# A change to a kernel

A Trainium2 kernel in Tile. Each change is traced through the code before it is run; then its result is given, and at the end why.

## The inputs

From the reference program:

~~~python
D_MODEL = 2048
BATCH = 1
SEQ = 256
DEPTH = 1
GRID_W = 64
GM_GROUPS = 8
GM_HEAD = 128
GM_WIDTH = GM_GROUPS * GM_HEAD
CHUNK = 128
NA_HEADS = 16
NA_HEAD_DIM = 64
NA_WIDTH = NA_HEADS * NA_HEAD_DIM
NA_KR = 8
NA_KC = 16
N_BRANCH = 2
IN_COLS = 2 * GM_WIDTH + 3 * NA_WIDTH + N_BRANCH * D_MODEL
D_FF = 5504
CONV_W = 3
RMS_EPS = 1e-6
LN_EPS = 1e-5
NEG_INF = -1e30
kernel_name = "hybrid_gmlp_natten_convffn_encoder"
_drawn_inputs = setup_inputs
def setup_inputs(seed: int = 0) -> dict:
    key = jax.random.key(seed)
    ks = jax.random.split(key, 17)
    f32 = jnp.float32
    n = lambda k, s: jax.random.normal(k, s, f32)
    return {
        "x": n(ks[0], (BATCH, SEQ, D_MODEL)),
        "norm_mix": 1.0 + 0.1 * n(ks[1], (DEPTH, D_MODEL)),
        "w_in": n(ks[2], (DEPTH, D_MODEL, IN_COLS)) * D_MODEL ** -0.5,
        "gm_ln_g": 1.0 + 0.1 * n(ks[3], (DEPTH, GM_WIDTH)),
        "gm_ln_b": 0.01 * n(ks[4], (DEPTH, GM_WIDTH)),
        "gm_w_s": n(ks[5], (DEPTH, GM_GROUPS, CHUNK, CHUNK)) * CHUNK ** -0.5,
        "gm_b_s": 1.0 + 0.1 * n(ks[6], (DEPTH, GM_GROUPS, CHUNK)),
        "na_rpb": 0.5 * n(ks[7], (DEPTH, NA_HEADS, 2 * NA_KR - 1, 2 * NA_KC - 1)),
        "w_branch": n(ks[8], (DEPTH, GM_WIDTH + NA_WIDTH, D_MODEL)) * GM_WIDTH ** -0.5,
        "w_out": n(ks[9], (DEPTH, D_MODEL, D_MODEL)) * D_MODEL ** -0.5,
        "norm_ffn": 1.0 + 0.1 * n(ks[10], (DEPTH, D_MODEL)),
        "w_up": n(ks[11], (DEPTH, D_MODEL, 2 * D_FF)) * D_MODEL ** -0.5,
        "conv_k": n(ks[12], (DEPTH, CONV_W, 2 * D_FF)) * CONV_W ** -0.5,
        "conv_b": 0.01 * n(ks[13], (DEPTH, 2 * D_FF)),
        "w_down": n(ks[14], (DEPTH, D_FF, D_MODEL)) * D_FF ** -0.5,
        "norm_final": 1.0 + 0.1 * n(ks[15], (D_MODEL,)),
    }
def setup_inputs(seed=0):
    import zlib
    import numpy as np
    out = dict(_drawn_inputs(seed))
    spreads = {}
    factors = {'gm_ln_b': 8.0, 'conv_b': 8.0}
    for name, (base, spread) in spreads.items():
        noise = np.random.default_rng([zlib.crc32(name.encode()), seed]).standard_normal(out[name].shape)
        drawn = base * np.exp(spread * noise) if base else spread * noise
        out[name] = __import__('jax').numpy.asarray(drawn.astype(out[name].dtype))
    for name, factor in factors.items():
        out[name] = (out[name] * factor).astype(out[name].dtype)
    return out
~~~

## The kernel

This version passes the check below. Parts that the changes do not touch are left out, as marked.

~~~python
from contextlib import ExitStack
import concourse.bass as bass
import concourse.tile as tile
from concourse import mybir
from concourse._compat import with_exitstack
from concourse.masks import make_identity
F32 = mybir.dt.float32
F32R = mybir.dt.float32r
AF = mybir.ActivationFunctionType
OP = mybir.AluOpType
AX = mybir.AxisListType
PSUM = bass.MemoryType.PSUM
T = 256
D = 2048
NT = T // 128
KD = D // 128
GMW = 1024
GMG = 8
HEADS = 16
NAW = 1024
DFF = 5504
NF = DFF // 128
IN_COLS = 2 * GMW + 3 * NAW + 2 * D
U0, V0, Q0, K0, VA0, GA0, GB0 = 0, 1024, 2048, 3072, 4096, 5120, 7168
RPB_R, RPB_C = 15, 31
NEG = -1e30
ROWS = T // 64
NBLK = 4
WIN = 32
WIN0 = (0, 8, 24, 32)
UNION = 40
HPG = 4
RUN = (ROWS - 1) * RPB_C + WIN
RMS_EPS = 1e-6
LN_EPS = 1e-5
# ... lines 36 to 57 stand in the diff
def trunk_kernel(ctx, tc, x, x_t, vecs, w_in, ln_g, ln_b, w_st, b_s, rpb, w_branch, w_out, w_up, w_down,
                 norm_final, out):
    nc = tc.nc
    ctx.enter_context(tc.manual_schedule())
    def pool(name, side="left", bufs=1, space=None):
        kw = {} if space is None else {"space": space}
        st = ExitStack()
        p = st.enter_context(tc.tile_pool(name=name, bufs=bufs, side=side, reuse_waits="tile", **kw))
        return p, st
    def keep(name, side="left", bufs=1, space=None):
        p, st = pool(name, side, bufs, space)
        ctx.push(st)
        return p
    psum = keep("psum", bufs=8, space=PSUM)
    const = keep("const")
    wpool = keep("weights")
    tmp = keep("tmp")
    hpool = keep("hT")
    ypool, y_st = pool("yT", "right")
    junk = tmp.tile([128, 512], F32, name="junk")
    def bank():
        return psum.tile([128, 512], F32, name="bank")
    pieces = []
    def plan(src, row0, nk, blocks):
        first = len(pieces)
        for k in range(0, nk, 2):
            pieces.append((src, row0 + k * 128, min(2, nk - k), blocks, 128 * src.shape[-1]))
        return first
    def plan_wide(src, row0, order, c0):
        first = len(pieces)
        for k in order:
            pieces.append((src, row0 + k * 128, 2, (c0, 512, 1, 0), 512))
        return first
# ... lines 91 to 94 left out
    def load_to(n):
        while n_loaded[0] < min(n, len(pieces)):
# ... lines 97 to 101 left out
            src, r0, kn, (c0, cn, nb, cs), step = pieces[i]
            w = wpool.tile([128, 2, 512], F32, name="wraw", bufs=LOAD_AHEAD)
            ld = src.shape[-1]
            if i == 0:
                for k in range(kn):
                    nc.sync.dma_start(w[:, k, :cn], src[r0:r0 + 128, c0 + k * step:c0 + k * step + cn])
            elif nb == 1:
                nc.sync.dma_start(
                    w[:, :kn, :cn],
                    bass.AP(tensor=src.tensor, offset=src.offset + r0 * ld + c0,
                            ap=[[ld, 128], [step, kn], [1, cn]]))
            else:
                for b in range(nb):
                    nc.sync.dma_start(
                        w[:, :kn, b * cn:(b + 1) * cn],
                        bass.AP(tensor=src.tensor, offset=src.offset + r0 * ld + c0 + b * cs,
# ... lines 118 to 121 left out
    def split_to(n):
        while n_split[0] < min(n, len(pieces)):
            i = n_split[0]
            n_split[0] += 1
            src, r0, kn, (c0, cn, nb, cs), step = pieces[i]
            w = raw.pop(i)
# ... lines 128 to 147 left out
    def at(i, f):
        tasks.setdefault(i, []).append(f)
    cur = [0]
    def run_tasks(i):
        while tasks.get(i):
            tasks[i].pop(0)()
    def begin(i):
        cur[0] = i
# ... lines 156 to 162 left out
    def natural(src, row0, nk, c0, cn, acts, done):
        n0 = plan(src, row0, nk, (c0, cn, 1, 0))
        return ("nat", n0, nk, cn, acts, done)
    def stationary(src, row0, nk, c0, cn, nb, cs, acts, done):
        n0 = plan(src, row0, nk, (c0, cn, nb, cs))
        return ("ws", n0, nk, cn * nb, acts, done)
    def spread_products(g, ps, i, h, l):
        kind, n0, nk, m, acts, done = g
        k0 = 2 * (i - n0)
        def high(k):
            for b, p in enumerate(ps):
                nc.tensor.matmul(p, h[:, k - k0, b * 128:(b + 1) * 128], acts(k), start=k == 0, stop=k == nk - 1)
        def low(k):
            for b, p in enumerate(ps):
                nc.tensor.matmul(p[:, :T], l[:, k - k0, b * 128:(b + 1) * 128], acts(k)[:, 0, :],
                                 start=False, stop=False)
        last = k0 + 2 >= nk
# ... lines 180 to 183 left out
        if len(lows) == 4 or last:
            while lows:
                lows.pop(0)()
        if last:
            high(nk - 1)
    def products(g, ps, i, b, h, l):
        kind, n0, nk, m, acts, done = g
        k0 = 2 * (i - n0)
        for kk in range(min(2, nk - k0)):
            k = k0 + kk
            a = acts(k)
            st, sp = k == 0, k == nk - 1
# ... lines 196 to 198 left out
            nc.tensor.matmul(p, xh, h[:, kk, :m], start=st, stop=False)
            nc.tensor.matmul(p, xl, h[:, kk, :m], start=False, stop=False)
            nc.tensor.matmul(p, xh, l[:, kk, :m], start=False, stop=sp)
    lows = []
    def run_group(g, by_block=0):
        kind, n0, nk, m, acts, done = g
        nblk = NT if kind == "nat" else m // 128
        n1 = n0 + (nk + 1) // 2
        ps = None
        for i in range(n0, n1 - by_block):
            begin(i)
            h, l = split_t.pop(i)
            if ps is None:
                ps = [bank() for _ in range(nblk)]
            if kind == "ws":
                spread_products(g, ps, i, h, l)
                continue
            for b in range(nblk):
                products(g, ps, i, b, h, l)
        if not by_block:
            done(ps, n1)
            return
        for b in range(nblk):
            for i in range(n1 - by_block, n1):
                if b == 0:
# ... lines 224 to 230 stand in the diff
            i = n0 + 2 * q
            own = odd if odd and n % 2 else split_room or room
            whole[i] = whole[i + 1] = None
            units[i], units[i + 1] = 1, 2
            b = boxes[q] = {}
            if stored:
                b["acts"] = {}
# ... lines 238 to 246 stand in the diff
        at(j, lambda: act_sums_split(box, room, name))
    def triple(p, x, h, l, st, sp):
        xh, xl = x
        nc.tensor.matmul(p, xh, h, start=st, stop=False)
        nc.tensor.matmul(p, xl, h, start=False, stop=False)
        nc.tensor.matmul(p, xh, l, start=False, stop=sp)
    def act_blocks(w, a11, a21, a12, a22):
        s3, n1, p2, s4 = (w[:, n * 128:(n + 1) * 128] for n in range(4))
        nc.vector.tensor_sub(s3, a11, a21)
        nc.vector.tensor_sub(n1, a22, a21)
        nc.vector.tensor_add(p2, n1, a11)
        nc.vector.tensor_sub(s4, a12, p2)
    def act_sums(a, box, room, early):
        w = room("f", F32)
        f = w[:, 0].rearrange("p (k t) -> p k t", k=2)
        if early:
            for kk in range(2):
                nc.scalar.activation(f[:, kk], xr[:, 2 * a + kk], AF.Copy, scale=gmix[:, 2 * a + kk:2 * a + kk + 1])
        else:
            nc.vector.tensor_add(f, a[:, :, 0, :].bitcast(F32), a[:, :, 1, :].bitcast(F32))
        act_blocks(w[:, 1], *(f[:, k, t * 128:(t + 1) * 128] for k in range(2) for t in range(2)))
        box["w"] = w
    def act_sums_split(box, room, name):
        w = box.pop("w")
# ... lines 271 to 277 stand in the diff
        r0, r1 = whole.pop(i), whole.pop(i + 1)
        t13, t24 = room("t13", F32), room("t24", F32)
        nc.vector.tensor_add(t13[:, 0], r0[:, 0], r0[:, 1])
        nc.vector.tensor_add(t24[:, 1], t13[:, 0], r1[:, 1])
        nc.vector.tensor_add(t13[:, 1], r0[:, 1], r1[:, 1])
        nc.vector.tensor_add(t24[:, 0], r1[:, 0], t24[:, 1])
        box["w"] = (t13, t24)
    def weight_sums_split(box, room):
        u = []
        for name, t in zip(("13", "24"), box.pop("w")):
            h, l = room("h" + name, F32R), room("l" + name, F32R)
            nc.scalar.activation(h, t, AF.Copy)
            nc.vector.tensor_sub(l, t, h.bitcast(F32))
            u.append((h, l))
        box["t"] = {1: [x[:, 0] for x in u[0]], 3: [x[:, 1] for x in u[0]],
                    2: [x[:, 1] for x in u[1]], 4: [x[:, 0] for x in u[1]]}
    def run_wide(g, tail=0):
# ... lines 295 to 306 stand in the diff
            if C is None:
                c = [bank() for _ in range(4)]
                C = [c[:2], c[2:]]
            if q not in quads:
                for t, c in ((0, 0), (0, 1), (1, 0), (1, 1)) if i > 1 else ((0, 0), (1, 0), (0, 1), (1, 1)):
                    plain(i, t, c)
                split_t.pop(i)
                continue
            st, sp = q == quads[0], q == quads[-1]
            k, k1 = order[2 * q:2 * q + 2]
            if r == 0:
                if st:
# ... lines 319 to 326 stand in the diff
            S, W = boxes[q]["acts"]["s"], boxes[q]["t"]
# ... lines 328 to 334 stand in the diff
            done[1](C, n1)
            return
        for t in range(NT):
            for c in range(2):
                for i in range(n1 - tail, n1):
                    if t == 0 and c == 0:
                        begin(i)
                    plain(i, t, c)
                done[1](C, t, c)
    def finish_tasks():
        i = cur[0] + 1
        while any(tasks.values()):
            run_tasks(i)
            i += 1
    ident = const.tile([128, 128], F32)
    make_identity(nc, ident)
    xin, xin_st = pool("xin")
    xs = xin.tile([128, NT, D], F32)
    xall = xin.tile([128, KD + KD * T], F32, name="xr")
    gmix, xr = xall[:, :KD], xall[:, KD:].rearrange("p (k t) -> p k t", t=T)
    def load_x(c0, n):
        nc.sync.dma_start(xs[:, :, c0:c0 + n],
                          bass.AP(tensor=x.tensor, offset=x.offset + c0, ap=[[D, 128], [128 * D, NT], [1, n]]))
# ... lines 358 to 363 stand in the diff
    load_xt(1, 1, nc.scalar)
    def load_late():
        nc.sync.dma_start(gffn, vecs[:, :KD])
        nc.sync.dma_start(ck.rearrange("p a b -> p (a b)"), vecs[:, KD:])
    def load_ws():
        nc.sync.dma_start(gm_pool["wsT"], w_st)
    one = const.tile([128, 1], F32)
    nc.vector.memset(one, 1.0)
    def sqrt_ready():
        nc.scalar.activation(one, one, AF.Sqrt)
    sqrt_ready()
    wake = bank()
    def keep_awake(n):
        for _ in range(n):
            nc.tensor.transpose(wake[:, :128], ident, ident)
    keep_awake(WAKE)
    def root(name, ssum, n, eps):
        a, r, s = (const.tile([128, ssum.shape[-1]], F32, name=f"{name}_{c}") for c in "ars")
        nc.vector.tensor_scalar(a, ssum, 1.0 / n, float(eps), op0=OP.mult, op1=OP.add)
        nc.scalar.activation(s, a, AF.Sqrt)
        return a, r, s
    def rstd(name, ssum, n, eps):
        return inverse(*root(name, ssum, n, eps))
    def inverse(a, r, s):
# ... lines 388 to 390 left out
        nc.vector.tensor_scalar(s, s, -0.5, 1.5, op0=OP.mult, op1=OP.add)
        nc.vector.tensor_mul(r, r, s)
        return r
    def bcast_cols(r):
        rb = const.tile([128, T], F32, name="rb")
# ... lines 396 to 411 left out
    def split_plain(p, dst):
        nc.scalar.activation(dst[:, 0, :], p, AF.Copy)
        nc.vector.tensor_sub(dst[:, 1, :], p, dst[:, 0, :].bitcast(F32))
# ... lines 415 to 421 left out
    x_pairs = [pair_of[hpool, f"h{c}"] for c in range(KD // 2)]
# ... lines 423 to 432 left out
    yT = []
    first_rooms = ("t13", "t24", "h13", "h24", "l13", "l24", "s0", "s1", "s2")
    def first_room(name, dt):
        return ypool.tile([128, 2, 512], dt, name=f"y{first_rooms.index('t13' if name == 'f' else name)}")
    def open_y():
        for k in range(KD // 2):
            yT.extend(new_pair(ypool, f"y{k}"))
# ... lines 440 to 442 left out
    gm_pool = {}
# ... lines 444 to 455 left out
    def ev_v_sums(P, i):
        def go():
            v = gm_pool["v"] = [gm_pool["p"].tile([128, GMW], F32, name=f"vg{t}") for t in range(NT)]
            gm_pool["v4"] = [[v[t][:, c * 512:(c + 1) * 512] for c in range(2)] for t in range(NT)]
            post_sums(P, gm_pool["v4"], junk)
        at(i + 1, go)
    def ev_v(ps, i):
        add_sums(ps, gm_pool["v4"])
        su = gm_pool["sum"] = const.tile([128, NT], F32, name="vsum")
        def gelu(t):
            v = gm_pool["v"][t]
# ... lines 467 to 470 left out
    def ln_stats():
        i = cur[0]
        nm = const.tile([128, NT], F32, name="nmu")
        s2 = const.tile([128, NT], F32, name="vs2")
        s4 = const.tile([128, NT, 2], F32, name="vs4")
        nr = const.tile([128, NT], F32, name="nmr")
        su = gm_pool["sum"]
        nc.vector.tensor_scalar(nm, su, -1.0 / GMW, None, op0=OP.mult)
        box = {}
        def squares(t):
            for c in range(2):
                nc.scalar.activation(junk, gm_pool["v"][t][:, c * 512:(c + 1) * 512], AF.Square,
                                     bias=nm[:, t:t + 1], accum_out=s4[:, t, c:c + 1])
        def scale():
            nc.vector.tensor_add(s2, s4[:, :, 0], s4[:, :, 1])
            box["r"] = rstd("ln", s2, GMW, LN_EPS)
            nc.vector.tensor_mul(nr, nm, box["r"])
        def normal(t):
            v = gm_pool["v"][t]
            nc.scalar.activation(v, v, AF.Identity, scale=box["r"][:, t:t + 1], bias=nr[:, t:t + 1])
        def affine(t):
            v = gm_pool["v"][t]
            nc.vector.tensor_mul(v, v, gm_pool["g"])
            nc.vector.tensor_add(v, v, gm_pool["b"])
# ... lines 495 to 500 left out
    def ev_u(j):
        def done(ps, i):
            G = gm_pool["p"]
            if j == 0:
                gm_pool["u"] = [G.tile([128, T], F32, name=f"u{b}") for b in range(8)]
            us = combine(ps)
            for b in range(4):
                nc.vector.tensor_mul(us[b], us[b], st1["rb"])
            def act():
                for b in range(4):
                    nc.scalar.activation(gm_pool["u"][j * 4 + b], us[b], AF.Gelu_apprx_tanh)
            at(i + 1, act)
            for b in range(4):
                at(i + 3 + b, lambda g=j * 4 + b: mix(g))
        return done
    def combine(ps):
        outs = []
        bs = []
        for p in ps:
            t = tmp.tile([128, T], F32, name="tb", bufs=3)
            nc.scalar.activation(t, p[:, T:], AF.Copy)
            a = tmp.tile([128, T], F32, name="ta", bufs=6)
            nc.vector.tensor_add(a, p[:, :T], t)
            outs.append(a)
        return outs
    def mix(g):
        p = bank()
        for t in range(NT):
            nc.tensor.matmul(p[:, t * 128:(t + 1) * 128], gm_pool["v"][t][:, g * 128:(g + 1) * 128],
                             gm_pool["wsT"][:, g, :], start=True, stop=True)
        y = gm_pool["p"].tile([128, T], F32, name="ya", bufs=1)
# ... lines 532 to 538 stand in the diff
            va = at_pool["va"] = [first_room(n, F32) for n in ("t13", "t24")]
            at_pool["va4"] = [[v[:, c] for c in range(2)] for v in va]
            post_sums(P, at_pool["va4"], junk)
        at(i + 1, go)
    def ev_va(ps, i):
        add_sums(ps, at_pool["va4"])
        va = at_pool["va"]
        def scale():
            for t in range(NT):
                nc.scalar.activation(va[t], va[t], AF.Copy, scale=st1["r"][:, t:t + 1])
        def windows(r):
            for b in range(NBLK):
                c0 = (r % 2) * 64 + WIN0[b]
                nc.gpsimd.dma_start(at_pool["v"][r * WIN:(r + 1) * WIN, b, :],
                                    va[r // 2][c0:c0 + WIN].rearrange("p a b -> p (a b)"))
        at(i + 1, scale)
        for r in range(ROWS):
            at(i + 2 + r // 2, lambda r=r: windows(r))
        at(i + 4, open_y)
    def in_blocks(t):
        return t.rearrange("p (r b c) -> p b c r", r=ROWS, b=NBLK)[:, :, ::-1, ::-1]
    def packed(t):
        return t.rearrange("p (b c r) -> p b c r", b=NBLK, r=ROWS)
    def ev_qk(j):
        def done(ps, i):
            a = combine(ps)
            rows_of = (slice(0, 64), slice(64, 128))
            def spread(b):
                A = at_pool["p"]
# ... lines 568 to 572 left out
                for s in range(2):
                    own, oth = rows_of[s], rows_of[1 - s]
                    qs = A.tile([128, T], F32R, name=f"qs{s}")
                    ks = A.tile([128, T], F32R, name=f"ks{s}")
                    nc.scalar.activation(packed(qs[own]), in_blocks(q[own]), AF.Copy)
                    nc.scalar.activation(ks[own], k[own], AF.Copy)
                    nc.scalar.activation(ks[oth], k[own], AF.Copy)
                    nc.vector.tensor_sub(packed(qs[oth]), in_blocks(q[own]), packed(qs[own]).bitcast(F32))
                    nc.vector.tensor_sub(KL[s][own], k[own], ks[own].bitcast(F32))
                    Q.append(qs)
# ... lines 583 to 587 left out
        return done
    def bias_start(i, g):
        A = at_pool["p"]
        runs = []
        def load(b, r):
# ... lines 593 to 595 left out
            nc.gpsimd.dma_start(
                runs[t][half * 64 + r:half * 64 + 64:ROWS, :, :RUN],
                bass.AP(tensor=rpb.tensor,
                        offset=rpb.offset + (g * HPG * RPB_R + ROWS + r) * RPB_C + WIN0[b] - 16 * b,
                        ap=[[1, 16], [RPB_R * RPB_C, HPG], [1, RUN]]))
        def keep_window(b):
            t, half = divmod(b, 2)
            own = slice(half * 64, (half + 1) * 64)
            bias = at_pool["bias", g][own, t]
# ... lines 605 to 609 left out
            def select(dst, src, n, side):
                sign, base, k0, k1 = side
                nc.gpsimd.affine_select(out=dst[:, :, k0:k1], in_=src[:, :, k0:k1] if src is dst else src,
                                        pattern=[[0, n], [4 * sign, k1 - k0]], compare_op=OP.is_ge, fill=NEG,
                                        base=base + 4 * sign * k0, channel_multiplier=sign)
            for h in range(HPG):
                run = runs[t][own, h]
                select(bias[:, h].rearrange("p (i k) -> p i k", k=WIN),
                       bass.AP(tensor=run.tensor, offset=run.offset, ap=[run.ap[0], [RPB_C, ROWS], [1, WIN]]),
# ... lines 619 to 623 left out
                at_pool["bias", g] = A.tile([128, NT, HPG, 128], F32, name="bias")
# ... lines 625 to 630 left out
    def attend(hp, i):
        A = at_pool["p"]
        box = {}
        def scores():
            Q, K, KL = at_pool.pop(("qk", hp))
            pp = [bank() for _ in range(2)]
            for s in range(2):
                for t in range(NT):
                    o = pp[s][:, t * ROWS * UNION:(t + 1) * ROWS * UNION].rearrange("p (r c) -> p r c", r=ROWS)
                    c, k0 = slice(t * 128, (t + 1) * 128), WIN0[2 * t]
                    for n, k in enumerate((K[s], KL[s])):
# ... lines 642 to 645 left out
            for s in range(2):
                for half in range(2):
                    own = slice(half * 64, (half + 1) * 64)
                    v = pp[s][own, :NT * ROWS * UNION].rearrange("p (t r c) -> p t r c", t=NT, c=UNION)
                    nc.vector.scalar_tensor_tensor(
                        sc[own, s].rearrange("p t (r c) -> p t r c", c=WIN), v[:, :, :, half * 8:half * 8 + WIN], 0.125,
                        bias[own, :, (2 * hp + s) % HPG].rearrange("p t (r c) -> p t r c", c=WIN),
                        op0=OP.mult, op1=OP.add)
            mx = const.tile([128, 2, NT], F32, name="mx", bufs=2)
            sm = const.tile([128, 2, NT], F32, name="sm", bufs=2)
            nc.vector.tensor_reduce(mx, sc, axis=AX.X, op=OP.max, negate=True)
            box.update(p=sc, mx=mx, sm=sm)
            if hp % 2 and hp < HEADS // 2 - 1:
                bias_start(cur[0] + 1, hp // 2 + 1)
        def soft():
            sc, mx, sm = box["p"], box["mx"], box["sm"]
# ... lines 662 to 666 left out
        def weigh():
            sc, sm = box["p"], box["sm"]
# ... lines 669 to 671 left out
        def turn():
            sc = box["p"]
# ... lines 674 to 680 left out
            box["pT"] = pT
        def apply():
            pT = box["pT"]
# ... lines 684 to 690 left out
            at_pool["done"] = at_pool.get("done", 0) + 1
            y = yT[GMG + hp]
# ... lines 693 to 699 left out
    mg = {}
    def gate_tile(br):
        mg["t", br] = mg["p"].tile([128, NT, 1024], F32, name=f"g{br}")
    def ev_gate(br, j):
        def done(ps, i):
            if j == 0:
                gate_tile(br)
            g = mg[br, j] = mg["t", br][:, :, j * 512:(j + 1) * 512]
            for t in range(NT):
                nc.scalar.activation(g[:, t, :], ps[t], AF.Sigmoid, scale=st1["r"][:, t:t + 1])
        return done
    def ev_gate_sums(br):
        def done(P, i):
            def go():
                gate_tile(br)
                mg["x", br] = [[mg["t", br][:, t, c * 512:(c + 1) * 512] for c in range(2)] for t in range(NT)]
                post_sums(P, mg["x", br], junk)
            at(i + 1, go)
        return done
    def ev_gate_wide(br):
        def done(ps, i):
            g = mg["t", br]
            add_sums(ps, mg["x", br])
            def sigmoid():
                for t in range(NT):
                    nc.scalar.activation(g[:, t, :], g[:, t, :], AF.Sigmoid, scale=st1["r"][:, t:t + 1])
            at(i + 1, sigmoid)
            for c in range(2):
                mg[br, 2 + c] = g[:, :, c * 512:(c + 1) * 512]
        return done
    def ev_branch(br, j):
        def done(ps, i):
            g = mg[br, j]
            for t in range(NT):
                nc.vector.tensor_mul(g[:, t, :], ps[t], g[:, t, :])
# ... lines 735 to 741 stand in the diff
        for c in range(half * 4, half * 4 + 4):
            mg["mT"] += new_pair(p, f"m{c}")
# ... lines 744 to 751 stand in the diff
            for kk in range(2):
                c = k2 * 2 + kk
                for t in range(NT):
                    nc.tensor.transpose(p[:, kk * T + t * 128:kk * T + (t + 1) * 128],
                                        g[:, t, c * 128:(c + 1) * 128], ident)
            k = j * 4 + k2 * 2
            split_pair(p, mg["mT"][k:k + 2], None)
    rs = {}
    def ev_sums(j, room):
        def done(P, i):
            x2 = rs["x2"]
            p1, p5, p6, p7 = P
            x11, x12, x21, x22 = (x2[:, t, c * 512:(c + 1) * 512] for t in range(2) for c in (j, j + 1))
            m = {}
            def first_half():
                ab, cd = room("t13", F32), room("t24", F32)
                m["v"], m["u3"], m["w"] = cd[:, 0], cd[:, 1], ab[:, 0]
                nc.scalar.activation(ab[:, 0], p1, AF.Copy)
                nc.vector.tensor_add(x11, p1, x11)
                nc.vector.tensor_sub(ab[:, 1], ab[:, 0], p6)
                nc.vector.tensor_add(m["v"], p5, ab[:, 1])
                nc.vector.tensor_add(m["u3"], p7, ab[:, 1])
# ... lines 774 to 780 left out
        return done
    def load_residual(j):
        nc.gpsimd.dma_start(rs["x2"][:, :, j * 512:(j + 1) * 512],
                            bass.AP(tensor=x.tensor, offset=x.offset + j * 512,
                                    ap=[[D, 128], [128 * D, NT], [1, 512]]))
    def ev_out(g):
        def done(ps, i):
# ... lines 788 to 801 left out
        return done
    def norm2():
        s = const.tile([128, NT], F32, name="ss2")
        nc.vector.tensor_reduce(s, rs["ss"], axis=AX.X, op=OP.add)
        r = rstd("n2", s, D, RMS_EPS)
        at(cur[0] + 3, lambda: rs.__setitem__("rb", bcast_cols(r)))
# ... lines 808 to 820 left out
    def ev_up(f0, nb):
        def done(ps, i):
            n = nb
            a = []
            own = {}
# ... lines 826 to 831 left out
            def conv(b):
# ... lines 833 to 838 left out
                for u, v, ch in c:
                    nc.vector.scalar_tensor_tensor(v[:, 1:], u[:, :T - 1], ck[:, 0, ch:ch + 1], v[:, 1:],
                                                   op0=OP.mult, op1=OP.add)
                    nc.vector.scalar_tensor_tensor(v[:, :T - 1], u[:, 1:], ck[:, 2, ch:ch + 1], v[:, :T - 1],
                                                   op0=OP.mult, op1=OP.add)
                at(cur[0] + 1, lambda: gate(b, c[0][1], c[1][1]))
            def gate(b, g, v):
                nc.scalar.activation(g, g, AF.Silu)
                nc.vector.tensor_mul(g, g, v)
                at(cur[0] + 1, lambda: split_plain(g, ff["a"][f0 + b]))
                own[b] = g
                if b and f0 // 2 in ff["kept"]:
                    at(cur[0] + 2, sums)
                    at(cur[0] + 3, sums_split)
            def sums():
                own["w"] = ff["more"].tile([128, 512], F32, name="sw")
                act_blocks(own["w"], *(own[k][:, t * 128:(t + 1) * 128] for k in range(2) for t in range(2)))
            def sums_split():
                o = ff["more"].tile([128, 2, 512], F32R, name="so")
                split_plain(own["w"], o)
# ... lines 859 to 862 left out
        return done
# ... lines 864 to 874 left out
    def ev_down(ps, i):
# ... lines 876 to 881 left out
        def columns(j):
            for t in range(NT):
                scale_columns(t, j)
            at(cur[0] + 3, fin["load"])
# ... lines 886 to 888 left out
    def finish_start():
        fin["part"] = const.tile([128, NT], F32, name="part")
        nc.vector.tensor_reduce(fin["part"], fin["ss"][:, :, 0:2], axis=AX.X, op=OP.add)
        nc.vector.tensor_scalar(fin["part"], fin["part"], 1.0 / D, RMS_EPS, op0=OP.mult, op1=OP.add)
    def finish(ps, t, c):
# ... lines 894 to 900 left out
        if c == 0:
            if t:
                fin["out"]()
            pt = fin["pt", t] = const.tile([128, 1], F32, name=f"p3{t}")
            nc.vector.tensor_scalar(pt, fin["ss"][:, t, 2:3], 1.0 / D, fin["part"][:, t:t + 1], op0=OP.mult, op1=OP.add)
            return
        pt, ss = fin["pt", t], fin["ss"][:, t, 3:4]
        a, r, q, e, both = (const.tile([128, 1], F32, name=f"{n}3{t}") for n in "arqeb")
        nc.scalar.activation(q, ss, AF.Sqrt, scale=1.0 / D, bias=pt)
        nc.vector.tensor_scalar(a, ss, 1.0 / D, pt, op0=OP.mult, op1=OP.add)
        nc.vector.reciprocal(r, q)
        nc.vector.scalar_tensor_tensor(e, r, r, a, op0=OP.mult, op1=OP.mult)
        nc.vector.tensor_scalar(e, e, -0.5, 1.5, op0=OP.mult, op1=OP.add)
        nc.vector.tensor_mul(both, r, e)
        def write():
            v = x2[:, t]
            o = out[0, t * 128:(t + 1) * 128]
            for u, w in ((v[:, :768], v[:, :768]), (y[:, 1], v[:, 1536:])):
                nc.vector.tensor_scalar(w, u, r, e, op0=OP.mult, op1=OP.mult)
            for u, w in ((y[:, 0], v[:, 1024:1536]), (v[:, 768:1024], v[:, 768:1024])):
                nc.scalar.activation(w, u, AF.Copy, scale=both)
            nc.sync.dma_start(o[:, :768], v[:, :768])
            nc.sync.dma_start(o[:, 1536:], v[:, 1536:])
            nc.scalar.dma_start(o[:, 768:1536], v[:, 768:1536])
        if t:
            write()
        else:
            fin["out"] = write
    w_in2 = w_in[0]
    w_br, w_o, w_u, w_d = w_branch[0], w_out[0], w_up[0], w_down[0]
    xt = lambda k: xT[k]
# ... lines 932 to 939 stand in the diff
        nc.vector.tensor_reduce(s, xsq, axis=AX.X, op=OP.add)
        st1["root"] = root("n1", s, D, RMS_EPS)
    def x_norm():
# ... lines 943 to 954 stand in the diff
    def g_gate(br, j):
        return natural(w_in2, 0, KD, (GA0, GB0)[br] + j * 512, 512, xt, ev_gate(br, j))
    def g_branch(br, j):
        return natural(w_br, br * 1024, 8, j * 512, 512, lambda k: yT[br * 8 + k], ev_branch(br, j))
# ... lines 959 to 976 stand in the diff
        g_up.append(stationary(w_u, 0, KD, f * 128, nb * 128, 2, DFF, lambda k: rs["h", k], ev_up(f, nb)))
    h_room = {n: f"h{i}" for i, n in enumerate(("t13", "t24", "h13", "h24", "l13", "l24", "s0", "s1"))}
    def down_room(name, dt):
        return hpool.tile([128, 2, 512], dt, name=h_room[name])
    def both_rooms(name, dt):
        n = ff[name] = ff.get(name, -1) + 1
        return (ff["twice"] if n % 2 else hpool).tile([128, 2, 512], dt, name=h_room[name])
    def stored(pair, box):
        n = ff["turn"] = ff.get("turn", -1) + 1
        o = down_room(f"s{n % 2}", F32R)
        nc.gpsimd.dma_start(o.bitcast(F32), ff["kept"][pair])
        box["s"] = sums_of(o)
    def down_order(g):
        free = [p for p in range(NF // 2) if p not in DOWN_PAIRS]
        kept = list(DOWN_PAIRS)
        pairs = [(kept if q in DOWN_QUADS[g] else free).pop(0) for q in range(NF // 2)]
# ... lines 993 to 999 stand in the diff
    preload[3] = [lambda: load_xt(2 * first_chunk + 1, 1)]
    for n, (c, _) in enumerate(X_TURN[2:]):
        preload.setdefault(n + 4, []).append(lambda c=c: load_xt(2 * c, 2))
    for n, i in enumerate(LOAD_ROWS):
        preload.setdefault(i, []).append(lambda n=n: load_x(512 * n, 512))
    at(0, lambda: x_split(0))
    at(0, lambda: split_to(1))
    at(1, lambda: x_split(2 * first_chunk))
    at(1, lambda: split_to(3))
    at(1, lambda: x_split(2 * first_chunk + 1))
    for c, i in X_TURN[2:]:
        at(i, lambda c=c: x_chunk(c))
    def x_stats(c, t):
        nc.scalar.activation(junk, xs[:, t, c * 512:(c + 1) * 512], AF.Square, accum_out=xsq[:, t, c:c + 1])
    for n, i in enumerate(STATS_AT):
        at(i, lambda n=n: x_stats(*divmod(n, 2)))
    at(NORM_AT, x_norm)
    at(LATE_AT, lambda: st1.__setitem__("rb", bcast_cols(st1["r"])))
    G, G_st = pool("gmlp", "right")
    gm_pool["p"] = G
    gm_pool["wsT"] = G.tile([128, GMG, 128], F32, name="wsT")
    gm_pool["g"] = G.tile([128, GMW], F32, name="lng")
    gm_pool["b"] = G.tile([128, GMW], F32, name="lnb")
    gm_pool["bs"] = G.tile([128, GMG, 128], F32, name="bsb")
    preload[LOAD_WS] = [load_ws]
    for n, (dst, src) in enumerate(((gm_pool["g"], ln_g), (gm_pool["b"], ln_b),
                                    (gm_pool["bs"].rearrange("p a b -> p (a b)"), b_s))):
        preload[LOAD_LN[n]] = [lambda dst=dst, src=src: nc.sync.dma_start(
            dst, bass.AP(tensor=src.tensor, offset=src.offset, ap=[[0, 128], [1, GMW]]))]
    preload.setdefault(LOAD_LATE, []).append(load_late)
    def open_attn():
        xin_st.close()
        A, at_pool["st"] = pool("attn")
        at_pool["p"] = A
        at_pool["kl"] = [A.tile([128, T], F32R, name=f"kl{s}") for s in range(2)]
        for s in range(2):
            nc.gpsimd.memset(at_pool["kl"][s][(1 - s) * 64:(2 - s) * 64].bitcast(F32), 0.0)
# ... lines 1037 to 1044 stand in the diff
        run_group(g)
    run_group(g_at[0])
    G_st.close()
    mg["p"], mg_st = pool("merge", "right")
    for g in g_at[1:]:
        run_group(g)
    run_group(g_m[0])
    assert at_pool["done"] == HEADS // 2
    at_pool["st"].close()
    open_m(0)
    s_room["p"], s_st = pool("sums")
    for g in g_m[1:]:
        run_group(g)
# ... lines 1058 to 1063 stand in the diff
    def open_x2():
        mg_st.close()
        y_st.close()
# ... lines 1067 to 1073 stand in the diff
    for g in g_o:
        run_wide(g)
    s_room["st"].close()
    for half in (1, 0):
        mg["m_st", half].close()
    fa, fa_st = pool("act")
    ctx.push(fa_st)
    ff["ap"] = [fa.tile([128, min(2, NF - k), 2, T], F32R, name=f"a{k // 2}") for k in range(0, NF, 2)]
    ff["a"] = [ff["ap"][k // 2][:, k % 2] for k in range(NF)]
    ff["more"], more_st = pool("more")
    fc = {}
    def open_conv():
        ff["p"], fc["st"] = pool("conv", "right")
    at(g_up[0][1] + 3, open_conv)
    for g in g_up:
        run_group(g)
    def open_twice():
        more_st.close()
        ff["twice"], twice_st = pool("twice")
        ctx.push(twice_st)
    at(g_dn[0][1] + 3, open_twice)
    def open_fin():
        fc["st"].close()
# ... lines 1097 to 1100 left out
    fin["ss"] = const.tile([128, NT, 4], F32, name="ss_3")
    at(g_dn[0][1] + 6, open_fin)
    def load_fin():
        j = fin["next"] = fin.get("next", -1) + 1
        fin["g", j] = fin["p"].tile([128, 512], F32, name="gfin", bufs=2)
        nc.gpsimd.dma_start(fin["g", j], bass.AP(tensor=norm_final.tensor, offset=norm_final.offset + j * 512,
# ... lines 1107 to 1116 left out
def kernel(**inputs):
# ... lines 1118 to 1135 left out
    for i, (shape, dtype) in enumerate(_OUTS):
# ... lines 1137 to 1141 left out
    got = tuple(r.results[0][f"out_{i}_dram"] for i in range(len(_OUTS)))
    return got[0]
~~~

## The check

Each version is built for the chip and then run in the instruction-level simulator with its race detector on. The run must end, and the outputs must be finite and agree with the reference within bounds. A version can fail by a data race, a semaphore race, a deadlock, NaN or inf, wrong values, a read of memory that it has not written, or a refusal by the build. The simulator fills memory that was never written with NaN and refuses most reads of bytes that still belong to an earlier tile. Tile gives a tile its slot at its first write; tiles of one tag take their slots in the order in which the code first writes them, while other ready work may be reordered; a deadlock over slots is found when the kernel is built.

## Change 1, to the kernel above

~~~diff
--- before.py
+++ after.py
@@ -36,22 +36,24 @@
 LOAD_AHEAD = 5
 SPLIT_AHEAD = 3
 WAKE = 14
-V_QUADS, V_ORDER = ((5, 6), (0, 1, 6, 7, 8, 9, 10, 11, 12, 13, 2, 3, 4, 5, 14, 15))
+V_QUADS, V_ORDER = ((5,), (0, 1, 6, 7, 8, 9, 10, 11, 12, 13, 2, 3, 4, 5, 14, 15))
 VA_QUADS, VA_ORDER = ((2, 4, 6), (6, 7, 0, 1, 2, 3, 10, 11, 4, 5, 14, 15, 12, 13, 8, 9))
 X_TURN = ((0, 0), (3, 1), (4, 2), (5, 3), (1, 4), (2, 5), (6, 6), (7, 9))
 SPLIT_TO = (2, 4, 4, 7, 8, 8, 11, 12, 12)
 STATS_AT, NORM_AT, LN_AT, LATE_AT, ATTN_AT = ((7, 8, 10, 11, 13, 14, 15, 16), 17, 31, 33, 2)
 LOAD_ROWS, LOAD_WS, LOAD_LN, LOAD_LATE = ((8, 11, 14, 17), 30, (24, 26, 28), 20)
 GELU_AT = (21, 18)
-X_SUMS = ((1, 5, 6), (2, 7, 10), (6, 18, 19))
-GATE_PAIRS = (2, 4, 6)
-GATE_QUADS = ((2, 4, 6), (1, 3, 5))
-GATE_ORDER = (tuple(range(16)), (0, 1, 4, 5, 2, 3, 8, 9, 6, 7, 12, 13, 10, 11, 14, 15))
-OUT_PAIRS = (3, 5)
-OUT_QUADS = ((3, 5), (1, 3))
-OUT_ORDER = (tuple(range(16)), (0, 1, 6, 7, 2, 3, 10, 11, 4, 5, 8, 9, 12, 13, 14, 15))
+X_SUMS = ((1, 5, 6), (2, 12, 13), (6, 18, 19))
+GATE_KEPT, GATE_MADE = (1, 2, 6), 4
+GATE_QUADS = ((0, 2, 4, 6), (2, 4, 6))
+GATE_ORDER = ((2, 3, 0, 1, 4, 5, 6, 7, 12, 13, 10, 11, 8, 9, 14, 15), (0, 1, 6, 7, 2, 3, 10, 11, 4, 5, 14, 15, 12, 13, 8, 9))
+KEEP_AT = (22, 25, 29)
+OUT_PAIRS = (0, 1, 2)
+OUT_QUADS = ((1, 3, 5), (1, 3, 5))
+OUT_ORDER = ((6, 7, 0, 1, 8, 9, 2, 3, 10, 11, 4, 5, 12, 13, 14, 15),) * 2
 TURN_X2 = (13, 1)
 Y_GAP = 224
+PAD = 16
 DOWN_PAIRS = (3, 5, 7, 9, 10, 12, 14, 16, 17, 19)
 DOWN_QUADS = (DOWN_PAIRS, (2, 4, 6, 8, 9, 11, 13, 14, 16, 18))
 @with_exitstack
@@ -224,7 +226,7 @@
                     begin(i)
                 products(g, ps, i, b, *split_t[i])
             done(ps, b)
-    def wide(src, row0, order, c0, acts, quads, room, done, sums=None, odd=None, stored=None, split_room=None, late=()):
+    def wide(src, row0, order, c0, acts, quads, room, done, sums=None, odd=None, stored=None, split_room=None):
         n0 = plan_wide(src, row0, order, c0)
         boxes = {}
         for n, q in enumerate(quads):
@@ -238,9 +240,8 @@
                 at(i - 4, lambda b=b, k=order[2 * q]: stored(k // 2, b["acts"]))
             else:
                 b["acts"] = sums[order[2 * q]]
-            j = i - 2 if q in late else i - 3
-            at(j, lambda i=i, b=b: weight_sums(i, b, room))
-            at(j + 1, lambda b=b, own=own: weight_sums_split(b, own))
+            at(i - 3, lambda i=i, b=b: weight_sums(i, b, room))
+            at(i - 2, lambda b=b, own=own: weight_sums_split(b, own))
         return ("wide", n0, order, acts, quads, boxes, done)
     def sum_acts_at(i, j, box, pair, room, name, early=False):
         at(i, lambda: act_sums(pair(), box, room, early))
@@ -271,7 +272,7 @@
         o = room(name, F32R)
         nc.scalar.activation(o[:, 0], w[:, 1], AF.Copy)
         nc.vector.tensor_sub(o[:, 1], w[:, 1], o[:, 0].bitcast(F32))
-        box["s"] = sums_of(o)
+        box["s"], box["tile"] = sums_of(o), o
     def sums_of(o):
         return [(o[:, 0, n * 128:(n + 1) * 128], o[:, 1, n * 128:(n + 1) * 128]) for n in range(4)]
     def weight_sums(i, box, room):
@@ -295,12 +296,17 @@
         kind, n0, order, acts, quads, boxes, done = g
         n1 = n0 + len(order)
         P = C = None
+        begun = set()
+        def first(t, c):
+            new = (t, c) not in begun
+            begun.add((t, c))
+            return new
         def x_of(k, t):
             a = acts(k)
             return a[:, 0, t * 128:(t + 1) * 128], a[:, 1, t * 128:(t + 1) * 128]
         def plain(i, t, c):
             h, l = split_t[i]
-            triple(C[t][c], x_of(order[i - n0], t), h[:, c], l[:, c], i == n0, i == n1 - 1)
+            triple(C[t][c], x_of(order[i - n0], t), h[:, c], l[:, c], first(t, c), i == n1 - 1)
         for i in range(n0, n1 - tail):
             begin(i)
             q, r = divmod(i - n0, 2)
@@ -319,8 +325,8 @@
                     P = [bank() for _ in range(4)]
                 (h0, l0), (h1, l1) = split_t[i], split_t[i + 1]
                 triple(P[0], x_of(k, 0), h0[:, 0], l0[:, 0], st, sp)
-                triple(C[0][0], x_of(k1, 0), h1[:, 0], l1[:, 0], False, False)
-                triple(C[0][1], boxes[q]["acts"]["s"][3], h1[:, 1], l1[:, 1], False, False)
+                triple(C[0][0], x_of(k1, 0), h1[:, 0], l1[:, 0], first(0, 0), False)
+                triple(C[0][1], boxes[q]["acts"]["s"][3], h1[:, 1], l1[:, 1], first(0, 1), False)
                 split_t.pop(i)
                 split_t.pop(i + 1)
                 continue
@@ -328,7 +334,7 @@
             triple(P[1], S[1], *W[1], st, sp)
             triple(P[3], S[0], *W[3], st, sp)
             triple(P[2], S[2], *W[2], st, sp)
-            triple(C[1][0], x_of(k1, 1), *W[4], False, False)
+            triple(C[1][0], x_of(k1, 1), *W[4], first(1, 0), False)
             if sp:
                 done[0](P, i)
         if not tail:
@@ -358,6 +364,7 @@
     def load_xt(k, n, queue=None):
         c = slice(KD + k * T if k else 0, KD + (k + n) * T)
         (queue or nc.sync).dma_start(xall[:, c], x_t[:, c])
+    const.tile([128, PAD], F32, name="pad")
     gffn = const.tile([128, KD], F32)
     ck = const.tile([128, 4, 2 * NF], F32)
     load_xt(0, 1, nc.scalar)
@@ -532,7 +539,7 @@
         for t in range(NT):
             nc.vector.tensor_add(y[:, t * 128:(t + 1) * 128], p[:, t * 128:(t + 1) * 128], gm_pool["bs"][:, g, :])
         nc.vector.tensor_mul(y, y, gm_pool["u"][g])
-        split_plain(y, yT[g])
+        at(cur[0] + 1, lambda: split_plain(y, yT[g]))
     at_pool = {}
     def ev_va_sums(P, i):
         def go():
@@ -735,7 +742,7 @@
             if br == 1:
                 for t in range(NT):
                     nc.vector.tensor_add(g[:, t, :], g[:, t, :], mg[0, j][:, t, :])
-                at(i + 2, lambda: turn_m(j))
+                at(i + 1 if j == 3 else g_gw[1][1] + 2 if j == 1 else i + 2, lambda: turn_m(j))
         return done
     def open_m(half):
         p, mg["m_st", half] = pool(f"mT{half}")
@@ -744,8 +751,6 @@
             mg["pairs"].append(pair_of[p, f"m{c}"])
     mg["mT"], mg["pairs"] = [], []
     def turn_m(j):
-        if j == 2:
-            open_m(1)
         g = mg[1, j]
         for k2 in range(2):
             p = bank()
@@ -932,8 +937,6 @@
     s_room = {}
     def sums_room(name, dt):
         return s_room["p"].tile([128, 2, 512], dt, name=name)
-    def odd_room(name, dt):
-        return s_room["odd"].tile([128, 2, 512], dt, name=name)
     xsq = const.tile([128, NT, 4], F32)
     def x_root():
         s = const.tile([128, NT], F32, name="ss1")
@@ -943,12 +946,11 @@
         st1["r"] = inverse(*st1["root"])
     at(NORM_AT, x_root)
     first_sums = {2 * q: {} for q, _, _ in X_SUMS}
-    g_v = wide(w_in2, 0, V_ORDER, V0, xt, V_QUADS, first_room, (ev_v_sums, ev_v), first_sums,
-               odd_room, late=V_QUADS[1:])
+    g_v = wide(w_in2, 0, V_ORDER, V0, xt, V_QUADS, first_room, (ev_v_sums, ev_v), first_sums)
     g_va = wide(w_in2, 0, VA_ORDER, VA0, xt, VA_QUADS, first_room, (ev_va_sums, ev_va), first_sums)
     for n, (q, i, j) in enumerate(X_SUMS):
         sum_acts_at(i, j, first_sums[2 * q], lambda q=q: q,
-                    lambda name, dt, i=i: first_room("s2" if name == "f" and i < 9 else name, dt), f"s{n}", True)
+                    lambda name, dt, i=i: first_room("s2" if name == "f" and i < 16 else name, dt), f"s{n}", True)
     g_u = [stationary(w_in2, 0, KD, U0 + j * 512, 512, 1, 0, xt, ev_u(j)) for j in range(2)]
     def g_qk(j):
         return stationary(w_in2, 0, KD, Q0 + j * 256, 256, 2, K0 - Q0, xt, ev_qk(j))
@@ -959,18 +961,28 @@
     g_at = [g_qk(0), g_gate(0, 0), g_qk(1), g_gate(1, 0), g_qk(2), g_gate(0, 1), g_qk(3), g_gate(1, 1),
             g_branch(0, 0), g_branch(0, 1)]
     g_m = [g_branch(1, 0), g_branch(1, 1)]
-    x_sums, m_sums = ({2 * q: {} for q in qs} for qs in (GATE_PAIRS, OUT_PAIRS))
+    x_sums, m_sums = ({2 * q: {} for q in qs} for qs in (GATE_KEPT + (GATE_MADE,), OUT_PAIRS))
     g_gw = [wide(w_in2, 0, GATE_ORDER[br], (GA0, GB0)[br] + 1024, xt, GATE_QUADS[br], sums_room,
                  (ev_gate_sums(br), ev_gate_wide(br)), x_sums) for br in range(2)]
     g_m2 = [g_branch(br, j) for j in (2, 3) for br in range(2)]
     g_o = [wide(w_o, 0, OUT_ORDER[g], g * 1024, lambda k: mg["mT"][k], OUT_QUADS[g], sums_room,
                 (ev_sums(2 * g, sums_room), ev_out(g)), m_sums) for g in range(2)]
-    for n, q in enumerate(GATE_PAIRS):
-        i = g_gw[0][1] - 3 + 3 * n
-        sum_acts_at(i, i + 1, x_sums[2 * q], lambda q=q: x_pairs[q], sums_room, f"s{n}")
+    dram = keep("dram", space=bass.MemoryType.DRAM)
+    x_kept = {q: dram.tile([128, 2, 512], F32, name=f"xsums{q}") for q in GATE_KEPT}
+    def keep_sums(q):
+        nc.gpsimd.dma_start(x_kept[q], first_sums[2 * q]["tile"].bitcast(F32))
+    def kept_sums(n, q):
+        o = sums_room(f"s{n}", F32R)
+        nc.gpsimd.dma_start(o.bitcast(F32), x_kept[q])
+        x_sums[2 * q]["s"] = sums_of(o)
+    for n, q in enumerate(GATE_KEPT):
+        at(KEEP_AT[n], lambda q=q: keep_sums(q))
+        at(g_gw[0][1] - 4 + n, lambda n=n, q=q: kept_sums(n, q))
+    sum_acts_at(g_gw[0][1] - 1, g_gw[0][1] + 1, x_sums[2 * GATE_MADE], lambda: x_pairs[GATE_MADE], sums_room, "s3")
     for n, q in enumerate(OUT_PAIRS):
-        i = g_o[0][1] + 3 + 3 * n
-        sum_acts_at(i, i + 1, m_sums[2 * q], lambda q=q: mg["pairs"][q], sums_room, f"s{n}")
+        i = g_m2[0][1] + 3 + 3 * n
+        sum_acts_at(i, i + 1, m_sums[2 * q], lambda q=q: mg["pairs"][q],
+                    lambda name, dt: sums_room("l24" if name == "f" else name, dt), f"s{n}")
     g_up = []
     for f in range(0, NF, 2):
         nb = min(2, NF - f)
@@ -993,7 +1005,6 @@
         return tuple(2 * p + kk for p in pairs for kk in range(2)) + (NF - 1,)
     g_dn = [wide(w_d, 0, down_order(g), g * 1024, lambda k: ff["a"][k], DOWN_QUADS[g], down_room,
                  (ev_sums(2 * g, down_room), ev_down if g == 0 else finish), stored=stored, split_room=both_rooms) for g in range(2)]
-    dram = keep("dram", space=bass.MemoryType.DRAM)
     ff["kept"] = {p: dram.tile([128, 2, 512], F32, name=f"sums{p}") for p in DOWN_PAIRS}
     first_chunk = X_TURN[1][0]
     preload[2] = [lambda: load_xt(2 * first_chunk, 1)]
@@ -1037,8 +1048,6 @@
         at_pool["v"] = A.tile([128, NBLK, NAW], F32, name="vw")
         bias_start(g_u[1][1] + 2, 0)
     at(g_u[0][1] + ATTN_AT, open_attn)
-    s_room["odd"], odd_st = pool("odd")
-    at(g_v[1] + 15, odd_st.close)
     run_wide(g_v)
     run_wide(g_va)
     for g in g_u:
@@ -1058,6 +1067,8 @@
     for g in g_gw:
         run_wide(g)
     s_st.close()
+    open_m(1)
+    s_room["p"], s_room["st"] = pool("sums")
     for g in g_m2:
         run_group(g)
     rs["ss"] = const.tile([128, NT, 4], F32, name="ss_2")
@@ -1067,7 +1078,6 @@
         xp, xp_st = pool("x2", "right")
         ctx.push(xp_st)
         rs["x2"] = xp.tile([128, NT, D], F32, name="x2")
-        s_room["p"], s_room["st"] = pool("sums")
         for j in range(4):
             load_residual(j)
     at(g_o[0][1] + 2, open_x2)
~~~

### Trace

1. Diff inventory.
   - Constants: V keeps quad 5 only; the second X_SUMS row moves to 12/13; gate, out and KEEP_AT tables are new; PAD is new.
   - `wide` loses `late`; weight sums always run at i-3 and i-2.
   - `act_sums_split` also stores `box["tile"]`.
   - `run_wide` takes start flags for banks C[t][c] from `first(t, c)`.
   - A `pad` tile of 64 bytes per partition joins const.
   - `mix` postpones `split_plain(y, yT[g])` by one step; it touches tag `ya` of pool gmlp.
   - `turn_m` times change; `open_m(1)` moves in front of g_m2.
   - `odd_room` and its pool go.
   - Gate sums of pairs 1, 2, 6 go to DRAM tiles and back into s0..s2; pair 4 is made in s3.
   - Out sums run during g_m2, with "f" mapped to tag l24; the second `sums` pool opens before g_m2; the dram pool opens earlier.

2. V and VA keys. V_ORDER[10:12] = (2, 3), key 2, made at steps 5/6 and used at 10. VA starts at piece 16: quad 2 has VA_ORDER[4]=2 at step 20, quad 4 key 4 at 24, quad 6 key 12 at 28. Sums are ready at 6, 13 and 19. Every lookup has a producer first.

3. Rooms in ypool. Sum 1 puts its "f" in s2 (y8) at 12, because 12 < 16, and reads it at 13. The previous y8 user was read at 6, the next is s2 at 19. At 18, `weight_sums_split` of VA quad 2 was registered during `wide`, before `sum_acts_at`, so the old t13 is read before "f" claims y0. No conflict arises there. For V quad 5, sums at 7 need pieces 10 and 11; SPLIT_TO[7] is 12. The body of `begin` is left out.

4. Start flags. In g_gw[0], quad 0 is at position 0: C[0][0] and C[0][1] start in the r == 0 branch, C[1][0] at r == 1, and C[1][1] in `plain` at position 2. Each bank gets exactly one start, because `begun` is filled at the call. In groups whose position 0 is plain, all four begin there, as `i == n0` gave. Each accumulator has its own bank, so a zero region of 2 KiB (the Trainium skill, PSUM) holds only one group. The flags are right.

5. Gate keys. GATE_ORDER[0] at positions 0, 4, 8, 12 is 2, 4, 12, 8; GATE_ORDER[1] at 4, 8, 12 is 2, 4, 12. x_sums holds 2, 4, 12, 8. With N the first piece of g_gw[0], `kept_sums` runs at N-4, N-3, N-2. g_m[1] occupies N-4..N-1 and the sums pool opens just before it. Quad 0 weight sums at N-3 and N-2 also find the pool. Pair 4 runs at N-1 and N+1, before N+12.

6. Is the DRAM round trip ordered? `keep_sums` stores at 22, 25, 29, after creation at 6, 13, 19; none of these tags is retaken before `open_y` at 36. The load reads the same tracked DRAM tile. The Trainium skill (DMA) says the same queue does not order two DMAs; the wait comes from Tile's dependency on that tile. Both sides are F32 views of [128,2,512], so no cast occurs.

7. PSUM around the gates. `turn_m(1)` moves to g_gw[1]+2, where C has four banks and P is not allocated until position 4; its two banks fit. It reads old g1, and the next g1 is first written after quad 6, near position 14. `turn_m(3)` runs at g_o[0]+1, ahead of P at position 2 and ahead of `open_x2` at +2, which closes merge.

8. `mix`, the changed line. The tile is `y = gm_pool["p"].tile([128, T], F32, name="ya", bufs=1)`: one slot. `ev_u.done(ps, i)` registers `at(i + 3 + b, lambda g=j * 4 + b: mix(g))` for b = 0..3 in one go. For j = 0 the group is pieces 32..39, so i = 40 and mix(0..3) stand in tasks[43], [44], [45], [46].

9. First trip: at 43, mix(0) writes ya and then calls `at(cur[0] + 1, lambda: split_plain(y, yT[g]))`. `at` appends, so among these two tasks[44] is mix(1), split(0). `tasks[i].pop(0)()` takes the front, thus mix(1) first. Middle trip: at 44, mix(1) asks for a new ya and writes it by `nc.vector.tensor_add(y[...], p[...], bs)`. That first write needs the slot of ya(0), whose last readers are `nc.scalar.activation(dst[:, 0, :], p, AF.Copy)` and the vector `tensor_sub` of split(0). Both are emitted after mix(1).

10. Can the readers go first? The kernel enters `tc.manual_schedule()`, so the issue order is taken as the code's order. VectorE's queue is strict FIFO (the Trainium skill, tensor engine page on queue depths): the add of mix(1) stands in front of the `tensor_sub` that would release its slot. The add waits for the release, and the release waits for an instruction behind the add. In the old code split_plain was inside mix, ahead of the next allocation, so one slot sufficed. A scheduler free to lift the ready `tensor_sub` over the blocked add would escape; nothing printed grants this under the manual schedule.

11. Last trip of `mix`: j = 1 gives i = 48, mixes at 51..54 and the last split at 55. g_at[0] covers 48..55, so that one lands before `G_st.close()`. The pool lifetime is fine, but the cycle of step 9 already arises at 44.

12. Out group. OUT_ORDER positions 2, 6, 10 are 0, 2, 4, keys of m_sums. Pairs 0..2 are filled by turn_m(0) and turn_m(1) before g_m2 begins, and sums run at +3/+4, +6/+7, +9/+10. l24 as "f" is read by +10, well before the weight split at g_o[0]'s first piece, +16. Left-side closes go sums, mT1, mT0, in stack order.

13. Space. During g_m2, mT is 32 KiB, sums 36, hT 32, y about 36, merge 16: 152 KiB plus const, tmp and weights. Weights' split buffers are left out, so the total cannot be formed; the down phase holds act 86, hT 32, x2 16, twice 16, about the same plus fin. No refusal is evident. The pad is never read.

14. Weighing. Keys, start flags, the DRAM store and reload, bank counts and pool order hold. The one fault met is the single-slot `ya`: its next writer is issued before the previous tile's deferred reader, on every trip with a successor. The build should report a slot deadlock; the remaining doubt is whether the scheduler may lift the ready reader over the blocked write.

Verdict before the run: it deadlocks (chance of passing: 17 in 100).

### Result

The version deadlocked.

~~~text
DeadlockException: Deadlock detected!
Tile ya_1332 (needed by I-1333, InstTensorTensor from kernel.py::540) is waiting for a slot of tag 'ya' (without tag= or offset=, a tile's tag is its name) of pool 'gmlp' (bufs=1); all of that tag's slots are held by ya_1289.
Tile wraw_1517 (needed by I-1518, InstDMACopy from kernel.py::117) is waiting for a slot of tag 'wraw' (without tag= or offset=, a tile's tag is its name) of pool 'weights' (bufs=5); all of that tag's slots are held by wraw_1317, wraw_1346, wraw_1390, wraw_1414, wraw_1467.
Tile bank_1506 (needed by I-1510, InstMatmult from kernel.py::176) is waiting for a slot of tag 'bank' (without tag= or offset=, a tile's tag is its name) of pool 'psum' (bufs=8); all of that tag's slots are held by bank_1211, bank_1212, bank_1213, bank_1214, bank_1329, bank_1357, bank_1397, bank_1505.
Tile bias_2296 (needed by I-2297, InstTensorScalarAffineSelect from kernel.py::619) is waiting for a slot of tag 'bias' (without tag= or offset=, a tile's tag is its name) of pool 'attn' (bufs=1); all of that tag's slots are held by bias_1474.
If the tiles on a line above must be live at the same time, raise bufs= for their tag or give some of them another tag.
  line 1149, in kernel: with _tile.TileContext(nc) as tc:
~~~

## Trying a fix

Steps 9 and 10 found it: `ya_1332`, needed by the `tensor_add` I-1333 at line 540, waits for the one `ya` slot held by `ya_1289`, whose deferred split is appended behind that `mix`. Putting the split first in its step keeps the deferral and needs no second slot.

~~~diff
--- before.py
+++ after.py
@@ -540,5 +540,5 @@
             nc.vector.tensor_add(y[:, t * 128:(t + 1) * 128], p[:, t * 128:(t + 1) * 128], gm_pool["bs"][:, g, :])
         nc.vector.tensor_mul(y, y, gm_pool["u"][g])
-        at(cur[0] + 1, lambda: split_plain(y, yT[g]))
+        tasks.setdefault(cur[0] + 1, []).insert(0, lambda: split_plain(y, yT[g]))
     at_pool = {}
     def ev_va_sums(P, i):
~~~

At 44 the split of `ya` from 43 now comes before `mix(1)`; the same holds at 45, 46 and 52 to 54, and the lone splits at 47 and 55 still precede `G_st.close()`. Both readers stand before the next write, so one slot suffices and no space is added. The wraw, bank and bias lines should be consequences of the blocked VectorE queue. The main risk is a later fault in the gate or out groups, or in space, that this deadlock hid. Chance of passing: 83 in 100.

The patched version passed the check.

The run confirms the reordering and shows no further fault behind the `wraw`, `bank` and `bias` lines; the patched version was not run on a chip. The patch cures the fault for the check and keeps one `ya` slot. It gives up a little of the deferral: the split now comes ahead of everything queued for its step, not behind it. No other printed line needs the same mend.

## Why change 1 failed

The deciding rule comes from the code and the message: with `bufs=1`, the next `ya` tile can be first written only once the previous one is released, and a reader that stands behind that write in VectorE's queue can never release it. Before the change `split_plain` stood inside `mix`, before the next allocation, so both readers were issued ahead of the next write and the single slot could be released for it.

On a chip. The build stops while the instructions are being ordered, so no program exists and nothing reaches a chip.

The trace in hindsight. The forecast was right, and by the true cause. Steps 8 to 10 decided it: one slot, append order, and the reader behind the blocked add.

One statement in step 14 is false: "on every trip with a successor". `mix(3)` runs at 46 and its split at 47, while `mix(4)` runs at 51, so that pair is in order; 6 of the 7 successions are inverted.

Step 10 left open whether the scheduler could lift the ready `tensor_sub`; the message settles that it did not. Step 3 leaned on the left-out body of `begin`. Step 13 had no full total; the patched version, with the same pools, was not refused for space. The trace named no second fault, and the patched version showed none.

To carry over. When a read of a tile is postponed through an appending task list, write out the list of the step where it lands. Find the first write that needs the tile's slot: with one slot that of the next tile of the tag, with n slots the first that finds all the tag's other slots held. Under the manual schedule, a read on the engine of that write, or one that waits for that engine's later work, must come before it.
